# A change to a kernel

A Trainium2 kernel in raw Bass. Each change is traced through the code before it is run; then its result is given, and at the end why.

## The inputs

From the reference program:

~~~python
D_MODEL = 1024
BATCH = 1
SEQ = 512
DEPTH = 1
DEC_BATCH = 1
DEC_SEQ = 64
PAST_LEN = 1024
CHUNK = 64
EPS = 1e-6
WINDOW = 128
A_HEADS = 8
A_KV_HEADS = 2
A_HEAD_DIM = 64
A_GROUP = A_HEADS // A_KV_HEADS
A_WIDTH = A_HEADS * A_HEAD_DIM
A_KV_WIDTH = A_KV_HEADS * A_HEAD_DIM
B_HEADS = 4
B_KEY_DIM = 128
B_VAL_DIM = 128
B_KEY_WIDTH = B_HEADS * B_KEY_DIM
B_WIDTH = B_HEADS * B_VAL_DIM
MIX_WIDTH = A_WIDTH + B_WIDTH
N_IN = A_WIDTH + 2 * A_KV_WIDTH + 2 * B_KEY_WIDTH + 2 * B_WIDTH
N_GROUPS = 4
EXPERTS_PER_GROUP = 4
N_EXPERTS = N_GROUPS * EXPERTS_PER_GROUP
TOP_K = 2
D_EXPERT = 256
kernel_name = "hybrid_swa_sink_hgrn2_hmoe_stream_step"
_drawn_inputs = setup_inputs
def setup_inputs(seed: int = 0) -> dict:
    key = jax.random.key(seed)
    ks = jax.random.split(key, 24)
    f32 = jnp.float32
    w_hist = min(WINDOW, PAST_LEN)
    nrm = lambda k, shape, scale: jax.random.normal(k, shape, f32) * scale
    return {
        "x_prompt": nrm(ks[0], (BATCH, SEQ, D_MODEL), 1.0),
        "x_sample": nrm(ks[1], (DEC_BATCH, DEC_SEQ, D_MODEL), 1.0),
        "cache_k": nrm(ks[2], (DEPTH, DEC_BATCH, w_hist, A_KV_HEADS, A_HEAD_DIM), 1.0),
        "cache_v": nrm(ks[3], (DEPTH, DEC_BATCH, w_hist, A_KV_HEADS, A_HEAD_DIM), 1.0),
        "state_hgrn": nrm(ks[4], (DEPTH, DEC_BATCH, B_HEADS, B_KEY_DIM, B_VAL_DIM), 0.5),
        "norm1_g": 1.0 + nrm(ks[5], (DEPTH, D_MODEL), 0.05),
        "w_in": nrm(ks[6], (DEPTH, D_MODEL, N_IN), D_MODEL ** -0.5),
        "attn_sink": nrm(ks[7], (DEPTH, A_HEADS), 0.5),
        "lower_bounds": nrm(ks[8], (DEPTH + 1, B_KEY_WIDTH), 0.1),
        "hgrn_norm_g": 1.0 + nrm(ks[9], (DEPTH, B_WIDTH), 0.05),
        "w_o": nrm(ks[10], (DEPTH, MIX_WIDTH, D_MODEL), MIX_WIDTH ** -0.5),
        "norm2_g": 1.0 + nrm(ks[11], (DEPTH, D_MODEL), 0.05),
        "w_router_group": nrm(ks[12], (DEPTH, D_MODEL, N_GROUPS), D_MODEL ** -0.5),
        "b_router_group": nrm(ks[13], (DEPTH, N_GROUPS), 0.01),
        "w_router_expert": nrm(ks[14], (DEPTH, N_GROUPS, D_MODEL, EXPERTS_PER_GROUP), D_MODEL ** -0.5),
        "b_router_expert": nrm(ks[15], (DEPTH, N_GROUPS, EXPERTS_PER_GROUP), 0.01),
        "w_gate": nrm(ks[16], (DEPTH, N_EXPERTS, D_MODEL, D_EXPERT), D_MODEL ** -0.5),
        "w_up": nrm(ks[17], (DEPTH, N_EXPERTS, D_MODEL, D_EXPERT), D_MODEL ** -0.5),
        "w_down": nrm(ks[18], (DEPTH, N_EXPERTS, D_EXPERT, D_MODEL), D_EXPERT ** -0.5),
        "final_norm_g": 1.0 + nrm(ks[19], (D_MODEL,), 0.05),
    }
def setup_inputs(seed=0):
    import zlib
    import numpy as np
    out = dict(_drawn_inputs(seed))
    spreads = {}
    factors = {'attn_sink': 5.756, 'b_router_group': 4.888, 'b_router_expert': 8.0}
    for name, (base, spread) in spreads.items():
        noise = np.random.default_rng([zlib.crc32(name.encode()), seed]).standard_normal(out[name].shape)
        drawn = base * np.exp(spread * noise) if base else spread * noise
        out[name] = __import__('jax').numpy.asarray(drawn.astype(out[name].dtype))
    for name, factor in factors.items():
        out[name] = (out[name] * factor).astype(out[name].dtype)
    return out
~~~

## The kernel

This version passes the check below. Parts that the changes do not touch are left out, as marked.

~~~python
from contextlib import ExitStack
import numpy as np
import concourse.bass as bass
from concourse import mybir
ALU = mybir.AluOpType
ACT = mybir.ActivationFunctionType
AX = mybir.AxisListType
F32 = mybir.dt.float32
F32R = mybir.dt.float32r
I32 = mybir.dt.int32
P = 128
D = 1024
KC = D // P
# ... lines 14 to 18 left out
NCHUNK = TOK // CHUNK
# ... lines 20 to 34 left out
AHEAD = UNROLL
# ... lines 36 to 43 left out
EARLY = NCHUNK + 2
# ... lines 45 to 57 left out
def program(nc, io):
    ctx = ExitStack()
    with ctx:
# ... lines 61 to 95 left out
        before = place("before", [P, NT, NE])
# ... lines 97 to 261 left out
            sem(n) for n in ("out_ready", "x2_ready", "ssq2_ready", "rstd2_ready", "h2_ready"))
        h2_stored = sems("h2_stored", NT)
        h2_turned, h2T_act, h2T_dve, logits_ready, logits_taken = (
            sem(n) for n in ("h2_turned", "h2T_act", "h2T_dve", "logits_ready", "logits_taken"))
        route_diff, route_exp, picks_ready, rank_ready, hot_ready, slots_ready = (
            sem(n) for n in ("route_diff", "route_exp", "picks_ready", "rank_ready", "hot_ready", "slots_ready"))
        over_hot_ready, over_slots_ready, over_ready = (
            sem(n) for n in ("over_hot_ready", "over_slots_ready", "over_ready"))
        k_stored, v_stored = sem("k_stored"), sem("v_stored")
        table_ready, steer_ready, xg_clear = sem("table_ready"), sem("steer_ready"), sem("xg_clear")
        expert_in, down_in = sems("expert_in", UNROLL), sems("down_in", UNROLL)
        gathered, stored = sems("gathered", UNROLL), sems("stored", 2)
        col_copied, dma_cleared = sem("col_copied"), sem("dma_cleared")
        x_turned_a, x_turned_b, xT_act, xT_dve, gu_ready, silu_ready, hh_ready = (
            sem(n) for n in ("x_turned_a", "x_turned_b", "xT_act", "xT_dve", "gu_ready", "silu_ready", "hh_ready"))
        hh_turned, hhT_ready, y_ready, y_act, y_dve = (
            sem(n) for n in ("hh_turned", "hhT_ready", "y_ready", "y_act", "y_dve"))
        gu_hi_done, gu_lo_done, gates_ready = sem("gu_hi_done"), sem("gu_lo_done"), sem("gates_ready")
        pair_in = [sems(f"pair_in{i}_", NT) for i in range(2)]
        sum_ready, ssq3_ready, rstd3_ready, final_ready = (
            sem(n) for n in ("sum_ready", "ssq3_ready", "rstd3_ready", "final_ready"))
        out_stored = sem("out_stored")
        groups = []
        for t in range(NT):
            groups.append(("f", t, "act"))
        groups += [("k", 0, "dve"), ("k", 1, "dve")]
        groups += [("v", 0, "act"), ("v", 1, "act")]
        groups += [("q", 2 * m, "dve") for m in range(GROUP)]
        first_filler = len(groups)
        groups += [("q", 2 * m + 1, "dve") for m in range(GROUP)]
        groups += [("i", t, "act") for t in range(NT)]
        groups += [("b", i, "dve") for i in range(2 * BH)]
        groups += [("g", t, "act") for t in (NT - 1, 0, 1, 2, 3)]
        ring_of = {"f": 0, "k": 1, "v": 1, "q": 2, "i": 3, "b": 4, "g": 5}
        emptied = {}
        count = {"act": 0, "dve": 0}
        for n, (_, _, who) in enumerate(groups):
            count[who] += 1
            emptied[n] = (who, count[who])
        last_of = {}
        for n, (kind, _, _) in enumerate(groups):
            last_of[ring_of[kind]] = n
        of_kind = {kind: [n for n, g in enumerate(groups) if g[0] == kind] for kind in ring_of}
        def wait_emptied(eng, kinds):
            for who, s in (("act", proj_act), ("dve", proj_dve)):
                last = [emptied[n][1] for k in kinds for n in of_kind[k] if emptied[n][0] == who]
                if last:
                    eng.wait_ge(s, max(last))
        late_q = of_kind["q"][GROUP:]
        slots = [late_q[0:2], late_q[2:4]] + [[n] for n in of_kind["i"]] + [of_kind["b"][2 * m:2 * m + 2] for m in range(BH)] + \
                [[n] for n in of_kind["g"]]
        assert len(slots) >= NCHUNK + 2
        def w_slot(k):
            return wo_raw if k == len(W_GROUPS) + 1 else ring[:, k % RING, :, :]
        def w_loaded(k):
            return 48 if k >= len(W_GROUPS) else 16
        def w_columns(k):
            return W_GROUPS[k][1] if k < len(W_GROUPS) else 512
        def w_high(k, c):
            if k >= len(W_GROUPS):
                return wo_chunks[(k - len(W_GROUPS)) * KC + c]
            return w_hi[k % RING][:, c, 0:w_columns(k)]
        def w_raw(k, c):
            raw = w_slot(k)[:, c, 0:w_columns(k)]
            if k < len(W_GROUPS) and W_GROUPS[k][0] == Q0:
                return raw.rearrange("p (b m d) -> p m b d", b=KV, m=GROUP)
            return raw
        def w_low(k):
            return w_lo_q if k < len(W_GROUPS) and W_GROUPS[k][0] == Q0 else w_lo[k % RING]
        def w_split(k, v):
            if k < len(W_GROUPS) and W_GROUPS[k][0] == Q0:
                return v.rearrange("p (m b d) -> p m b d", b=KV, m=GROUP)
# ... lines 334 to 340 stand in the diff
        out_half = kf[0:DEC, 0, :]
        def half_home(n):
            return {"f": logf, "i": vf, "g": gg}[groups[n][0]][0:DEC, NT - 1, :]
        def bank(b, n=512):
            return ps[:, b, 0:n]
        def turned_bank(t):
            return 0 if t == NT - 1 else 2
        def rank_cols(t):
            return ps[:, 6, (t - NT + 1) * NE:(t - NT + 2) * NE] if t >= NT - 1 else ps[:, 4, t * NE:(t + 1) * NE]
        def tok(t):
            return slice(t * P, t * P + rows_of(t))
        first = 0
        block = ctx.enter_context(nc.Block())
        @block.sync
        def _(sp):
            def store_out(t):
                sp.wait_ge(final_ready, t + 1)
                dst = io["y_p"][tok(t), :] if t < PROMPT_TILES else io["y_s"]
                sp.dma_start(dst, pair[0:rows_of(t), t, 0:D]).then_inc(out_stored, 16)
            def w_group(k):
                if k < len(W_GROUPS):
                    a, n = W_GROUPS[k]
                    sp.dma_start(w_slot(k)[:, :, 0:n],
                                 io["w_in"][:, a:a + n].rearrange("(c p) n -> p c n", p=P)).then_inc(w_in[k], 16)
                else:
                    cols = slice(512 * (k - len(W_GROUPS)), 512 * (k - len(W_GROUPS)) + 512)
                    att = io["w_o"][0:HEADS * HD, cols].rearrange("(b m d) n -> b d m n", b=KV, m=GROUP)
                    for b in range(KV):
                        sp.dma_start(w_slot(k)[b * HD:(b + 1) * HD, 0:GROUP, :], att[b]).then_inc(w_in[k], 16)
                    sp.dma_start(w_slot(k)[:, GROUP:KC, :],
                                 io["w_o"][HEADS * HD:, cols].rearrange("(h p) n -> p h n", p=P)).then_inc(w_in[k], 16)
            sp.dma_start(g1_rows, io["g1"].rearrange("(c p) -> c p", p=P)).then_inc(gains_in, 16)
            for t in range(NT):
                src = io["x_p"][tok(t), :] if t < PROMPT_TILES else io["x_s"]
                sp.dma_start(x_first[0:rows_of(t), t, :], src).then_inc(x_in[t], 16)
                if t == 0:
                    for part in range(2):
                        rows = slice(part * KC // 2, (part + 1) * KC // 2)
                        sp.dma_start(w_slot(0)[:, rows, :], io["w_in"][:, F0:F0 + BW].rearrange(
                            "(c p) n -> p c n", p=P)[:, rows, :]).then_inc(w_first[part], 16)
                if t == 1:
                    sp.dma_start(lb_t[:, :], io["lower"].rearrange("a k -> (a k)").partition_broadcast(P)).then_inc(
                        lb_in, 16)
            w_group(1)
            for b in range(KV):
                sp.dma_start(sink_bc[b * CHUNK:(b + 1) * CHUNK, :],
                              io["sink"][b * GROUP:(b + 1) * GROUP].partition_broadcast(CHUNK)).then_inc(small_in, 16)
            sp.dma_start(ng_bc[:, :], io["ng"].partition_broadcast(P)).then_inc(small_in, 16)
            sp.dma_start(w_route[:, :, 0:NG], io["w_rg"].rearrange("(c p) g -> p c g", p=P)).then_inc(small_in, 16)
            for g in range(NG):
                sp.dma_start(w_route[:, :, NG + g * EPG:NG + (g + 1) * EPG],
                              io["w_re"][g].rearrange("(c p) e -> p c e", p=P)).then_inc(small_in, 16)
            sp.dma_start(b_route[:, 0:NG], io["b_rg"].partition_broadcast(P)).then_inc(small_in, 16)
            sp.dma_start(b_route[:, NG:NG + NE], io["b_re"].rearrange("g e -> (g e)").partition_broadcast(P)).then_inc(
                small_in, 16)
            sp.dma_start(kout[:, 0, :], io["cache_k"]).then_inc(ck_in, 16)
            sp.dma_start(V[:, 4, :], io["cache_v"]).then_inc(cv_in, 16)
            sp.dma_start(io["k_win_s"][0:CHUNK, :], io["cache_k"][CHUNK:WINDOW, :]).then_inc(out_stored, 16)
            sp.dma_start(io["v_win_s"][0:CHUNK, :], io["cache_v"][CHUNK:WINDOW, :]).then_inc(out_stored, 16)
            for k in range(RING, len(W_GROUPS) + 2):
                sp.wait_ge(proj_ready, last_of[min(k - RING, len(W_GROUPS) - 2)] + 1)
                w_group(k)
                if k == 3:
                    sp.wait_ge(v_ready, NT)
                    sp.dma_start(io["v_win_p"], V[:, PROMPT_TILES - 1, :]).then_inc(v_stored, 16)
                    sp.dma_start(io["v_win_s"][CHUNK:WINDOW, :], V[0:DEC, 5, :]).then_inc(v_stored, 16)
            sp.wait_ge(kout_ready, 1)
            sp.dma_start(io["k_win_p"], kout[:, 0, :]).then_inc(k_stored, 16)
            sp.dma_start(io["k_win_s"][CHUNK:WINDOW, :], kout[0:DEC, 1, :]).then_inc(k_stored, 16)
            sp.dma_start(g2_bc[:, :], io["g2"].partition_broadcast(P)).then_inc(gains_in, 16)
            sp.dma_start(s_sample[:, :].rearrange("k (h v) -> k h v", h=BH),
                         io["state"].rearrange("h k v -> k h v")).then_inc(s_in, 16)
# ... lines 413 to 478 left out
        def _(pool):
# ... lines 480 to 489 left out
            def rstd(which, t, n, scale, waited, signal, src=None, dst=None, rows=P):
                pool.wait_ge(waited, t + 1)
                src = stats[:, which, t:t + 1] if src is None else src
                dst = stats[:, which + 3, t:t + 1] if dst is None else dst
# ... lines 494 to 590 left out
            for s in range(UNROLL):
                following = s + 1 + AHEAD
                if s < UNROLL - 1:
                    pool.wait_ge(x_turned_b, s + 2)
                    gather(following % UNROLL, table_tok[:, following:following + 1])
# ... lines 596 to 628 left out
        def _(act):
# ... lines 630 to 673 left out
                    ins = act.activation(vT[:, t * HALF:(t + 1) * HALF], bank(b, HALF), ACT.Copy)
                elif kind == "i":
                    ins = act.activation(vf[0:rows_of(t), t, :], ps[0:rows_of(t), b, :], ACT.Copy, scale=scale)
                else:
                    ins = act.activation(gg[0:rows_of(t), t, :], ps[0:rows_of(t), b, :], ACT.Silu, scale=scale)
                ins.then_inc(proj_act, 1)
            first_squares(0)
            h_high(0)
            act.wait_ge(dve_consts, 1)
            high(0, 0, 4)
            high(0, 4, KC)
            h_high(1)
            first_squares(1)
            first_squares(2)
            act.wait_ge(lb_diff, 1)
            act.activation(lb_t[:, :], lb_t[:, :], ACT.Exp).then_inc(lb_exp, 1)
            h_high(2)
            for n in range(first_filler):
                if groups[n][2] == "act":
                    empty(n)
                kind, index, _ = groups[n]
                if kind == "f" and index < 2:
                    h_high(3 + index)
                    first_squares(3 + index)
                if (kind, index) == ("f", 2):
                    high(1, 0, KC)
                if kind == "v":
                    high(2, index * KC // 2, (index + 1) * KC // 2)
                if (kind, index) == ("q", 2):
                    act.wait_ge(v_turned, 1)
                    for tile in range(PROMPT_TILES):
                        act.activation(V[:, tile, :], ps[:, 7, tile * P:(tile + 1) * P], ACT.Copy,
                                       scale=stats[:, 3, tile:tile + 1]).then_inc(v_ready, 1)
                    act.activation(V[0:DEC, 5, :], ps[0:DEC, 6, 0:KVW], ACT.Copy,
                                   scale=stats[0:DEC, 3, NT - 1:NT]).then_inc(v_ready, 1)
                if (kind, index) == ("q", 4):
                    high(3, 0, KC)
                if groups[n][0] == "k" and groups[n][1] == 1:
                    for t in range(NT):
                        act.wait_ge(f_ready, t + 1)
                        act.activation(logf[0:rows_of(t), t, :], logf[0:rows_of(t), t, :], ACT.Ln).then_inc(logf_ready, 1)
            def exps(c):
                lo, hi, _, _ = window(c)
                par = c % 2
                act.wait_ge(negm_ready, c + 1)
                act.activation(small[:, 3, par, :], small[:, 2, par, :], ACT.Exp)
                for m in range(GROUP):
                    last = act.activation(s_buf[:, par, m, lo:hi], s_buf[:, par, m, lo:hi], ACT.Exp,
                                          bias=small[:, 1, par, m:m + 1], accum_out=small[:, 4, par, m:m + 1])
                last.then_inc(exp_done, 1)
            def pt_before(c):
                act.wait_ge(p_turned, c + 1)
                act.wait_ge(pv_done, c - 1)
                act.activation(pt[:, c % 2, 0, :], bank(4), ACT.Copy).then_inc(pt_act, 1)
            def cum_exps(t):
                r = rows_of(t)
                qin, kin, qex, _, kdec, _ = hgrn_buffers(t)
                act.wait_ge(cum_ready, t + 1)
                if t:
                    act.wait_ge(rec_sum, t)
                cums = ps[:, 2:4, :].rearrange("p b (h w t) -> p (b h) w t", h=2, w=2)
                act.activation(qin[:, :, 0:r], cums[:, :, 0, 0:r], ACT.Exp).then_inc(cum_exp, 1)
                act.activation(kin[:, :, 0:r], cums[:, :, 0, 0:r], ACT.Exp, scale=-1.0).then_inc(cum_exp, 1)
                act.activation(qex[:, :, 0:r], cums[:, :, 1, 0:r], ACT.Exp).then_inc(cum_exp, 1)
                act.activation(kdec[0:r, :, :], ps[0:r, 5, :].rearrange("p (h k) -> p h k", h=BH),
                               ACT.Exp).then_inc(cum_exp, 1)
            def rec_squares(t):
                r = rows_of(t)
                act.wait_ge(rec_sum, t + 1)
                for h in range(BH):
                    cols = slice(h * BK, (h + 1) * BK)
                    last = act.activation(logf[0:r, t, cols], ps[0:r, 5, cols], ACT.Square,
# ... lines 746 to 754 stand in the diff
                for n in fill:
                    if groups[n][2] == "act":
                        empty(n)
                if has_before(s - 1) and s - 1 < NCHUNK:
                    pt_before(s - 1)
                if s < NCHUNK:
                    exps(s)
                if s in splits:
                    high(*splits[s])
            def second_norm(t):
                act.wait_ge(x2_ready, 2 * t + 2)
                r = rows_of(t)
                if t >= 2:
                    act.wait_ge(h2_stored[t - 2], 16)
                    act.wait_ge(h2_turned, t - 1)
                act.activation(h2[0:r, t % 2, :], x[0:r, t, :], ACT.Square,
                               accum_out=stats[0:r, 1, t:t + 1]).then_inc(ssq2_ready, 1)
            def h2T_half(t):
                act.wait_ge(h2_turned, t + 1)
                act.activation(h2T[:, 0:512], bank(turned_bank(t)), ACT.Copy).then_inc(h2T_act, 1)
            def mix_high(t):
                r = rows_of(t)
                act.wait_ge(rec_turned, t + 1)
                act.activation(mix_hi[:, BH:KC, 0:r], bank(6).rearrange("p (h t) -> p h t", h=BH)[:, :, 0:r],
                               ACT.Copy).then_inc(mix_hi_done, 1)
                act.activation(mix_hi[:, 0:BH, 0:r], mixT[:, 0:BH, tok(t)], ACT.Copy).then_inc(mix_hi_done, 1)
            def logf_high(t):
                r = rows_of(t)
                act.wait_ge(cum_ready, t)
                act.activation(logf_parts[0:r, 0, :], logf[0:r, t, :], ACT.Copy).then_inc(logf_ready, 1)
            for t in range(1, NT):
                mix_high(t - 1)
                if t == 1:
                    high(len(W_GROUPS), 6, KC)
                else:
                    second_norm(t - 2)
                cum_exps(t)
                if t < NT - 1:
                    logf_high(t + 1)
                if t == 1:
                    high(len(W_GROUPS) + 1, 0, KC)
                else:
                    h2T_half(t - 2)
                rec_squares(t)
            mix_high(NT - 1)
            second_norm(NT - 2)
            h2T_half(NT - 2)
            for half in range(2):
                act.wait_ge(out_ready, 2 * (NT - 1) + half + 1)
                if half:
                    act.wait_ge(x2_ready, 2 * (NT - 1) + 1)
                act.activation(out_half, ps[DEC:P, half, :], ACT.Copy).then_inc(half_copied, 1)
            second_norm(NT - 1)
            h2T_half(NT - 1)
            def x_high(s, half):
                act.wait_ge((x_turned_a, x_turned_b)[half], s + 1)
                act.activation(xT_hi[:, 4 * half:4 * half + 4, :], bank(1 + half).rearrange("p (c t) -> p c t", c=4),
                               ACT.Copy).then_inc(xT_act, 1)
            def gu_high(slot, first, last):
                for q in range(first, last):
                    act.activation(gu_hi[slot % 2][:, :, 2 * q:2 * q + 2, :], we_gu[slot][:, :, 2 * q:2 * q + 2, :],
                                   ACT.Copy).then_inc(gu_hi_done, 1)
            act.wait_ge(expert_in[0], 32)
            gu_high(0, 0, KC // 2)
            act.wait_ge(route_diff, 1)
            act.activation(rb[:, :, :], rb[:, :, :], ACT.Exp).then_inc(route_exp, 1)
            x_high(0, 0)
            x_high(0, 1)
            act.wait_ge(expert_in[1], 32)
            gu_high(1, 0, KC // 2)
            act.sem_inc(y_act, 2)
            def first_of_next(i, half):
# ... lines 827 to 832 left out
            def split_ahead(slot, i, half):
# ... lines 834 to 837 left out
                elif slot == UNROLL - 1 and i is first:
# ... lines 839 to 869 left out
        def _(dve):
# ... lines 871 to 888 left out
            def low(k, first, last):
                n = w_columns(k)
                for c in range(first, last):
                    dve.wait_ge(w_hi_done, KC * k + c + 1)
                    out, hi = w_split(k, w_low(k)[:, c, 0:n]), w_split(k, w_high(k, c)).bitcast(F32)
                    if k < len(W_GROUPS) and W_GROUPS[k][0] == Q0:
                        for b in range(KV):
                            ins = dve.scalar_tensor_tensor(out[:, :, b, :], w_raw(k, c)[:, :, b, :], g1_col[:, c:c + 1],
                                                           hi[:, :, b, :], ALU.mult, ALU.subtract)
                    elif k < len(W_GROUPS):
                        ins = dve.scalar_tensor_tensor(out, w_raw(k, c), g1_col[:, c:c + 1], hi, ALU.mult, ALU.subtract)
                    else:
                        ins = dve.tensor_tensor(out, w_raw(k, c), hi, ALU.subtract)
                    ins.then_inc(w_lo_done, 1)
# ... lines 903 to 906 left out
            low(0, 0, KC)
# ... lines 908 to 938 left out
            low(1, 0, KC)
# ... lines 940 to 966 left out
            for n in range(first_filler):
                if groups[n][2] == "dve":
                    empty(n)
                if groups[n][:2] == ("k", 1):
                    gate_f(NT - 1)
                    low(2, 0, KC)
                if groups[n][:2] == ("q", 6):
                    low(3, 0, KC)
# ... lines 975 to 1084 left out
                dve.wait_ge(rstd2_ready, t + 1)
                if t == 0:
                    dve.wait_ge(gains_in, 32)
                if t >= 2:
                    dve.wait_ge(h2_stored[t - 2], 16)
                    dve.wait_ge(h2_turned, t - 1)
                dve.scalar_tensor_tensor(h2[0:r, t % 2, :], x[0:r, t, :], stats[0:r, 4, t:t + 1], g2_bc[0:r, :],
                                         ALU.mult, ALU.mult).then_inc(h2_ready, 1)
            def h2T_half(t):
                dve.wait_ge(h2_turned, t + 1)
                dve.tensor_copy(h2T[:, 512:1024], bank(turned_bank(t) + 1)).then_inc(h2T_dve, 1)
            def take_logits(t):
                r = rows_of(t)
                dve.wait_ge(logits_ready, t + 1)
                if t == 0:
                    dve.wait_ge(small_in, ALL_SMALL)
                    dve.wait_ge(consts, 2)
                    dve.wait_ge(k_stored, 32)
                    dve.memset(picks[rows_of(NT - 1):P, NT - 1, :, :], 0.0)
                dve.tensor_tensor(logits[0:r, t, :], ps[0:r, 7, 0:NG + NE], b_route[0:r, :],
                                  ALU.add).then_inc(logits_taken, 1)
            scratch = rt[:, :, :].rearrange("p a b -> p (a b)")
            def pick(t):
                r = rows_of(t)
                quads = logits[0:r, t, :].rearrange("p (k j) -> p k j", j=4)
                theirs = quads.unsqueeze(2).to_broadcast([r, 5, 4, 4])
                own = quads.unsqueeze(3).to_broadcast([r, 5, 4, 4])
                above, equal = (scratch[0:r, a * 80:a * 80 + 80].rearrange("p (k i j) -> p k i j", i=4, j=4)
                                for a in range(2))
                place_of = scratch[0:r, 160:180]
                group_is = scratch[0:r, 180:184]
                dve.wait_ge(logits_taken, t + 1)
                dve.tensor_tensor(above, theirs, own, ALU.is_gt)
                chain(dve.tensor_tensor(equal, theirs, own, ALU.is_equal))
                chain(dve.tensor_tensor(equal, equal, lower_j[0:r, :, :].unsqueeze(1).to_broadcast([r, 5, 4, 4]),
                                        ALU.mult))
                chain(dve.tensor_tensor(above, above, equal, ALU.add))
                chain(dve.tensor_reduce(place_of, above.rearrange("p k i j -> p (k i) j"), AX.X, ALU.add))
                chain(dve.tensor_scalar(group_is, place_of[:, 0:4], 0.0, None, ALU.is_equal))
                spread = group_is.unsqueeze(2).to_broadcast([r, NG, EPG])
                places = place_of[:, 4:20].rearrange("p (g e) -> p g e", g=NG)
                for i in range(2):
                    dve.scalar_tensor_tensor(picks[0:r, t, i, :].rearrange("p (g e) -> p g e", g=NG), places, float(i),
                                             spread, ALU.is_equal, ALU.mult)
                chain(dve.scalar_tensor_tensor(both[0:r, t, :].rearrange("p (g e) -> p g e", g=NG), places, 2.0,
                                               spread, ALU.is_lt, ALU.mult))
                if t == 0:
                    dve.tensor_copy(before[:, 1, :], both[:, 0, :]).then_inc(picks_ready, 1)
                elif t < NT - 1:
                    dve.tensor_tensor(before[:, t + 1, :], before[:, t, :], both[:, t, :],
                                      ALU.add).then_inc(picks_ready, 1)
                else:
                    dve.sem_inc(picks_ready, 1)
            def mark_blocks(t):
                r = rows_of(t)
                dve.tensor_tensor(block_hot[0:r, t, :, :, :],
                                  picks[0:r, t, :, :].unsqueeze(2).to_broadcast([r, 2, 2, NE]),
                                  slot_val[0:r, t, :, :].unsqueeze(3).to_broadcast([r, 2, 2, NE]), ALU.mult)
            def mark_slots(t):
                r = rows_of(t)
                mine = scratch[0:r, 0:2 * NE].rearrange("p (i e) -> p i e", i=2)
                dve.wait_ge(rank_ready, (NT - 2, NT - 1, NT + 1)[max(t - NT + 3, 0)])
                chain(dve.tensor_tensor(mine, picks[0:r, t, :, :],
                                        rank_cols(t)[0:r].unsqueeze(1).to_broadcast([r, 2, NE]), ALU.mult))
                chain(dve.tensor_reduce(rk[0:r, t, :], mine, AX.X, ALU.add))
                hot = slot_hot_a[0:r, t, :, :] if t < NT - 1 else slot_hot_b[0:r, :, :]
                dve.tensor_tensor(hot, iota_p[0:r, :].unsqueeze(1).to_broadcast([r, 2, P]),
                                  rk[0:r, t, :].unsqueeze(2).to_broadcast([r, 2, P]), ALU.is_equal).then_inc(hot_ready, 1)
            for s, fill in enumerate(slots):
                if s == EARLY + 1:
                    inner_and_states(0)
                    gain(1)
                if s == EARLY + 2:
# ... lines 1158 to 1163 stand in the diff
                    elif n in halved:
                        add_half(n)
                if s < NCHUNK:
                    softmax_head(s)
                if 1 <= s <= NCHUNK:
                    pt_with(s - 1)
                if 2 <= s < NCHUNK + 2:
                    take_o(s - 2)
                if s == EARLY:
                    chain(dve.memset(hgrn_buffers(0)[3], 0.0))
                    dve.wait_ge(kout_turned, 1)
                    chain(dve.tensor_copy(kout[:, 0, :], ps[:, 6, 0:P]))
# ... lines 1176 to 1182 stand in the diff
                r = rows_of(t)
                mix_lo_t = mix_lo[:, :, 0:r] if t < NT - 1 else mix_hi[:, :, DEC:P]
                dve.wait_ge(mix_hi_done, 2 * t + 1)
                dve.tensor_tensor(mix_lo_t[:, BH:KC, :], bank(6).rearrange("p (h t) -> p h t", h=BH)[:, :, 0:r],
                                  mix_hi[:, BH:KC, 0:r].bitcast(F32), ALU.subtract)
                dve.wait_ge(mix_hi_done, 2 * t + 2)
                dve.tensor_tensor(mix_lo_t[:, 0:BH, :], mixT[:, 0:BH, tok(t)], mix_hi[:, 0:BH, 0:r].bitcast(F32),
                                  ALU.subtract).then_inc(rec_taken, 1)
            def logf_low(t):
                r = rows_of(t)
                dve.wait_ge(logf_ready, NT + t - 1)
                dve.tensor_tensor(logf_parts[0:r, 1, :], logf[0:r, t, :], logf_parts[0:r, 0, :].bitcast(F32),
                                  ALU.subtract).then_inc(f_ready, 1)
            for t in range(1, NT):
                if t >= 2:
                    add_out(t - 2, 1)
                mix_low(t - 1)
                if t == 1:
                    low(len(W_GROUPS), 6, KC)
                    dve.wait_ge(proj_ready, len(groups))
                    chain(dve.memset(hgrn_buffers(1)[3], 0.0))
                operands(t)
                if t == 1:
                    low(len(W_GROUPS) + 1, 0, 4)
                else:
                    make_h2(t - 2)
                inner_and_states(t)
                if t == 1:
                    low(len(W_GROUPS) + 1, 4, KC)
                else:
                    h2T_half(t - 2)
                add_out(t - 1, 0)
                if t < NT - 1:
                    logf_low(t + 1)
                if t >= 2:
                    take_logits(t - 2)
                normed(t)
                if t < NT - 1:
                    gain(t + 1)
                if t >= 2:
                    pick(t - 2)
            add_out(NT - 2, 1)
            mix_low(NT - 1)
            make_h2(NT - 2)
            for t in range(NT - 2):
                mark_blocks(t)
            h2T_half(NT - 2)
            add_out(NT - 1, 0)
            for t in range(NT - 2):
                mark_slots(t)
            take_logits(NT - 2)
            pick(NT - 2)
            mark_blocks(NT - 2)
            add_out(NT - 1, 1)
            make_h2(NT - 1)
            mark_slots(NT - 2)
            h2T_half(NT - 1)
            take_logits(NT - 1)
            pick(NT - 1)
            mark_blocks(NT - 1)
            mark_slots(NT - 1)
            dve.wait_ge(slots_ready, 1)
            dve.tensor_scalar(table_tok[:, 0:NE], ps[:, 5, NE:2 * NE], float(NOWHERE // 2), None,
                              ALU.add).then_inc(table_ready, 1)
            dve.tensor_scalar(table[:, 0:NE], ps[:, 5, 0:NE], float(NOWHERE), None, ALU.add).then_inc(table_ready, 1)
            dve.wait_ge(rank_ready, NT + 1)
            dve.tensor_copy(rank_v[:, 0:NT - 1, :], ps[:, 4, 0:(NT - 1) * NE].rearrange("p (t e) -> p t e", e=NE))
            dve.tensor_copy(rank_v[:, NT - 1:NT + 1, :], ps[:, 6, 0:2 * NE].rearrange("p (t e) -> p t e", e=NE))
            top_g = scratch[:, 0:NT]
            tops = scratch[:, 8:8 + 2 * NT].rearrange("p (t i) -> p t i", i=2)
            chain(dve.tensor_reduce(top_g, logits[:, :, 0:NG], AX.X, ALU.max))
            dve.tensor_tensor(rb[:, :, 0:4], logits[:, :, 0:NG], top_g.unsqueeze(2).to_broadcast([P, NT, 4]), ALU.subtract)
# ... lines 1255 to 1343 left out
            def split_ahead(slot, i, half):
                if slot in (1, 2):
                    gu_low(slot + 1, UNROLL * i + slot + 1, 2 * half, 2 * half + 2)
                elif slot == UNROLL - 1 and i is first:
                    first_of_next(i, half)
                elif slot == UNROLL - 1:
                    with dve.If(i < turns - 1):
                        first_of_next(i, half)
            def take_y(i, slot):
                dve.wait_ge(y_ready, UNROLL * i + slot + 1)
                dve.wait_ge(stored[slot % 2], 16 * (2 * i + slot // 2 + 1))
                dve.tensor_copy(y[:, slot % 2, 512:1024], bank(5 + 2 * (slot % 2))).then_inc(y_dve, 1)
            def group_of_blocks(i):
                for slot in range(UNROLL):
                    s = UNROLL * i + slot
                    split_ahead(slot, i, 0)
                    dve.wait_ge(silu_ready, s + 1)
                    dve.tensor_tensor(hh[:, :], sg[:, :], ps[:, 0, FE:2 * FE], ALU.mult).then_inc(hh_ready, 1)
                    x_low(s + 1, 0)
                    x_low(s + 1, 1)
                    if slot < UNROLL - 1:
                        split_ahead(slot, i, 1)
                    dve.wait_ge(hh_turned, s + 1)
                    dve.tensor_copy(hhT[:, slot % 2, :, :], ps[:, 3, 0:2 * P].rearrange("p (c t) -> p c t", c=2)
                                    ).then_inc(hhT_ready, 1)
                    if i is first and slot in (0, 3):
                        (weights if slot == 0 else steering)()
                    if slot == UNROLL - 1:
                        split_ahead(slot, i, 1)
                    if slot:
                        take_y(i, slot - 1)
                    if i is first and slot == 1:
                        over_marks()
                take_y(i, UNROLL - 1)
            group_of_blocks(first)
            over_table()
            dve.wait_ge(steer_ready, 1)
            turns = dve.value_load(steer[0:1, 0:1], min_val=NE // UNROLL, max_val=BLOCKS // UNROLL)
            with dve.Fori(1, turns) as i:
                group_of_blocks(i)
            def weigh(t):
                r = rows_of(t)
                for i in range(2):
                    dve.wait_ge(pair_in[i][t], 16)
                    dve.scalar_tensor_tensor(x[0:r, t, :], pair[0:r, t, i * D:(i + 1) * D], gates[0:r, i, t:t + 1],
                                             x[0:r, t, :], ALU.mult, ALU.add).then_inc(sum_ready, 1)
                    dve.wait_ge(sum_ready, 2 * t + i + 1)
            def final(t):
                r = rows_of(t)
                dve.wait_ge(rstd3_ready, t + 1)
                dve.scalar_tensor_tensor(pair[0:r, t, 0:D], x[0:r, t, :], stats[0:r, 5, t:t + 1], gf_bc[0:r, :],
                                         ALU.mult, ALU.mult).then_inc(final_ready, 1)
            dve.wait_ge(gates_ready, 1)
            weigh(0)
            weigh(1)
            for t in range(2, NT):
                weigh(t)
                final(t - 2)
            final(NT - 2)
            final(NT - 1)
        @block.tensor
        def _(pe):
            def turn_x(t):
                r = rows_of(t)
                pe.wait_ge(x_in[t], 16)
                if t >= 3:
                    pe.wait_ge(hT_dve, t - 2)
                for c in range(KC):
                    b = 2 + 2 * (t % 3) + c // 4
                    last = pe.transpose(ps[:, b, (c % 4) * P:(c % 4) * P + r], x_first[0:r, t, c * P:(c + 1) * P],
                                        ident[0:r, 0:r])
                last.then_inc(turned, 1)
            def project(n, following=None):
                kind, i, _ = groups[n]
                k = ring_of[kind]
                if n >= 2:
                    who, v = emptied[n - 2]
                    pe.wait_ge(proj_act if who == "act" else proj_dve, v)
                fresh = i == 0 and kind != "v"
# ... lines 1423 to 1429 stand in the diff
                    if kind in "fig":
                        cols = slice(0, 512)
                        h_parts = (hT_hi[:, c, tok(i)], h_lo(c)[:, tok(i)])
                        w_parts = (hi[:, c, cols], lo[:, c, cols])
                        out = ps[0:rows_of(i), b, 0:cols.stop - cols.start]
                        stationary, moving = h_parts, w_parts
                    else:
                        m, half = ("kv".index(kind), i) if kind in "kv" else (i // 2, i % 2)
                        cols, toks = slice(m * P, (m + 1) * P), slice(half * HALF, (half + 1) * HALF)
                        stationary = (hi[:, c, cols], lo[:, c, cols])
                        moving = (hT_hi[:, c, toks], h_lo(c)[:, toks])
                        out = bank(b, HALF)
                    if n in halved:
                        if c:
                            pe.matmul(out, hT_both[:, c, 0:DEC], moving[1], start=False, stop=False)
                        last = pe.matmul(ps[:, b, :], hT_both[:, c, :], moving[0], start=c == 0, stop=c == KC - 1)
                        if c == 0:
                            pe.matmul(out, hT_both[:, c, 0:DEC], moving[1], start=False, stop=False)
                        continue
                    pe.matmul(out, stationary[0], moving[0], start=c == 0, stop=False)
                    pe.matmul(out, stationary[0], moving[1], start=False, stop=False)
                    last = pe.matmul(out, stationary[1], moving[0], start=False, stop=c == KC - 1)
                last.then_inc(proj_ready, 1)
            def stay_busy(n, b=7):
                for _ in range(n):
                    pe.matmul(ps[:, b, 0:P], ident[:, :], ident[:, :], start=True, stop=True)
            pe.wait_ge(consts, 1)
            pe.wait_ge(gains_in, 16)
            pe.transpose(ps[:, 1, 0:KC], g1_rows, ident[0:KC, 0:KC]).then_inc(turned, 1)
            turn_x(0)
            stay_busy(8)
            for t in range(NT):
                pe.wait_ge(hT_dve, t + 1)
                project(t, t + 1 if t < NT - 1 else None)
            pe.wait_ge(ck_in, 16)
            pe.wait_ge(hT_dve, NT)
            pe.wait_ge(dve_consts, 2)
            for t in range(NT):
                r = rows_of(t)
                at_row = ps[:, 6, tok(t)] if t < PROMPT_TILES else ps[:, 5, 0:r]
                pe.matmul(at_row, ones[0:r, :], pt_flat[0:r, t * P:t * P + r], start=True, stop=True)
            pe.transpose(ps[:, 7, 0:P], kout[:, 0, :], ident[:, :]).then_inc(cache_turned, 1)
            for n in range(NT, first_filler):
                project(n)
                if groups[n][:2] == ("q", 0):
                    pe.wait_ge(cache_taken, 1)
                    wait_emptied(pe, "v")
                    for t in range(PROMPT_TILES):
                        pe.transpose(ps[:, 7, t * P:(t + 1) * P], vT[:, tok(t)], ident[:, :])
                    pe.transpose(ps[0:DEC, 6, 0:P], vT[:, tok(NT - 1)], ident[:, :]).then_inc(v_turned, 1)
            def scores(c):
                lo, hi, _, start = window(c)
                pe.wait_ge(qbd_ready, KV * (c + 1))
                if c == 0:
                    wait_emptied(pe, "k")
                    pe.wait_ge(cache_taken, 1)
                else:
                    pe.wait_ge(scores_taken, c)
                for m in range(GROUP):
                    last = pe.matmul(ps[:, 2 + m // 2, (m % 2) * 2 * P + lo:(m % 2) * 2 * P + hi], qbd[:, c % 2, m, :],
                                     kT[:, start:start + hi - lo], start=True, stop=True)
                last.then_inc(scores_ready, 1)
            def turn_p(c):
                pe.wait_ge(p_ready, c + 1)
                if c == 1:
                    pe.wait_ge(dve_consts, 3)
                if c >= 1:
                    pe.wait_ge(pt_dve, c)
                if c >= 3:
                    pe.wait_ge(pt_act, c - 2)
                r = P if c % 2 else CHUNK
                for m in range(GROUP):
                    if has_before(c):
# ... lines 1503 to 1599 left out
            for s, fill in enumerate(slots):
                if s == EARLY:
# ... lines 1602 to 1613 left out
                if s == EARLY:
                    pe.wait_ge(kout_ready, 1)
                    inner(0)
                if s == EARLY + 1:
# ... lines 1618 to 1747 left out
            def group_of_blocks(i):
                for slot in range(UNROLL):
                    s = UNROLL * i + slot
                    following = (slot + 1) % UNROLL
# ... lines 1752 to 1761 left out
                    pe.wait_ge(gathered[following], 16 * (i + (slot + 1) // UNROLL + 1))
                    turn_half(following, 0, x_turned_a)
                    turn_half(following, 1, x_turned_b)
# ... lines 1765 to 1772 left out
                if i is first:
# ... lines 1774 to 1812 left out
~~~

## The check

Each version is built for the chip and then run in the instruction-level simulator with its race detector on. The run must end, and the outputs must be finite and agree with the reference within bounds. A version can fail by a data race, a semaphore race, a deadlock, NaN or inf, wrong values, a read of memory that it has not written, or a refusal by the build. The simulator fills memory that was never written with NaN and refuses most reads of bytes that still belong to an earlier tile.

## Change 1, to the kernel above

~~~diff
--- before.py
+++ after.py
@@ -334,7 +334,7 @@
             return v
         def h_lo(c):
             return (hT_lo_a, hT_lo_b)[c // (KC // 2)][:, c % (KC // 2), :]
-        splits = {3: (4, 0, 4), 4: (4, 4, KC), 8: (5, 0, 4), 9: (5, 4, KC),
+        splits = {3: (4, 0, 4), 4: (4, 4, KC), 7: (5, 0, 4), 8: (5, 4, KC),
                   EARLY + 2: (len(W_GROUPS), 0, 3), EARLY + 3: (len(W_GROUPS), 3, 6)}
         halved = [n for n, (kind, t, _) in enumerate(groups) if kind in "fig" and t == NT - 1]
         assert rows_of(NT - 1) == DEC and 2 * DEC == P
@@ -746,9 +746,10 @@
                                           accum_out=osq[0:r, h:h + 1])
                 last.then_inc(osq_ready, 1)
             for s, fill in enumerate(slots):
-                if s == EARLY:
+                if s == EARLY - 1:
                     wait_emptied(act, "b")
                     act.activation(qf[:, :, :], qf[:, :, :], ACT.Silu).then_inc(qf_ready, 1)
+                if s == EARLY:
                     cum_exps(0)
                 if s == EARLY + 2:
                     rec_squares(0)
@@ -1158,6 +1159,8 @@
                     normed(0)
                 if 1 <= s <= NCHUNK:
                     softmax_tail(s - 1)
+                    if s - 1 in splits:
+                        low(*splits[s - 1])
                 for n in fill:
                     if groups[n][2] == "dve":
                         empty(n)
@@ -1176,7 +1179,7 @@
                     dve.tensor_copy(kout[0:DEC, 1, :], ps[0:DEC, 6, P:2 * P]).then_inc(kout_ready, 1)
                     operands(0)
                     gain(0)
-                if s in splits:
+                if s in splits and s >= EARLY:
                     low(*splits[s])
             chain(dve.memset(logits[:, :, :], 0.0))
             def mix_low(t):
@@ -1423,7 +1426,7 @@
                 b = n % 2
                 hi, lo = w_hi[k % RING], w_low(k)
                 for c in range(KC):
-                    if c == 5 and following is not None:
+                    if c == (2 if n else 5) and following is not None:
                         turn_x(following)
                     if fresh:
                         pe.wait_ge(w_lo_done, KC * k + c + 1)
~~~

### Trace

1. Hunks in order.
- Hunk 1: `splits` keys 8, 9 become 7, 8: `high(5, ...)` on ScalarE and `low(5, ...)` on VectorE move earlier; they touch `w_hi[5 % RING]`, `w_lo[5 % RING]`, `w_hi_done`, `w_lo_done`.
- Hunk 2: ScalarE `wait_emptied(act, "b")` and the `qf` Silu (`qf_ready`) move from slot EARLY to EARLY - 1; `cum_exps(0)` stays.
- Hunks 3 and 4: VectorE `low(*splits[k])` for k < EARLY moves from the end of slot k to slot k+1, before that slot's `empty(n)`.
- Hunk 5: `turn_x(following)` moves from c = 5 to c = 2 for n ≥ 1; banks `2 + 2 * (t % 3) + c // 4`, `hT_dve`, `turned`.

2. Constants. Tokens 512 + 64 = 576, NT = 5, NCHUNK = 9, EARLY = 11, GROUP = 4, BH = 4. Groups: f 0-4, k 5-6, v 7-8, q 9-12, `first_filler` 13, late q 13-16, i 17-21, b 22-29, g 30-34 (t = 4, 0, 1, 2, 3). Slots: 0 [13,14], 1 [15,16], 2-6 i [17]..[21], 7 [22,23], 8 [24,25], 9 [26,27], 10 [28,29], 11 [30], 12-15 [31]..[34]. `last_of`: ring 3 is 21, ring 4 is 29. The ring value is not printed. In the passing code `high(3, ...)` runs at ("q", 4) and `low(2, ...)` at k1; q has its own `w_lo_q`, which suggests RING = 2. Then `w_group(5)` waits `proj_ready >= last_of[3] + 1 = 22`, the end of slot 6.

3. Hunk 1, ScalarE. `high(5, 0, 4)` now ends slot 7. Does it overwrite `w_hi[1]` while i projections still read it? Group 21 is the last reader, and ScalarE's `empty(21)` in slot 6 follows that projection; the load of ring 5 is itself held behind `proj_ready >= 22`. The body of `high` and of `empty` is left out. The `w_hi_done` order is unchanged: ring 4 (slots 3, 4), ring 5 (7, 8), ring 6 (13, 14). Could waiting for the load block it? The load needs only projection 21, which depends on nothing in slot 7.

4. Hunks 3 and 4, VectorE. Keys 3, 4, 7, 8 run at s = 4, 5, 8, 9, all inside `1 <= s <= 9`. Keys 13, 14 pass `s >= 11` and run as before. No split is dropped or doubled; `w_lo_done` counts 33-40 then 41-48 in order. Key 8 at the old place 9 would have needed s = 10 and been lost, which the shift avoids. TensorE needs `w_lo_done >= 33..40` at group 22 (slot 7); VectorE supplies them in slots 4, 5, waiting only on `w_hi_done` from ScalarE slots 3, 4. Group 30 has i = 4, so `fresh` is false there; group 31 waits for 41-48, supplied by slot 9.

5. Group 30 reads ring 5 without the `fresh` wait. What orders it after `low(5, ...)`? `project(30)` waits `emptied[28]` on `proj_dve`; VectorE's `empty(28)` is in slot 10, after `low(5, 4, 8)` in slot 9, now even one group of instructions earlier than the old end of slot 9. The order is no weaker than before. Overwrite of `w_lo[1]`: `low(5, 0, 4)` waits `w_hi_done >= 41`, which follows projection 21 through step 3. For `low(4, ...)` into `w_lo[0]`, the `w_hi_done` waits travel with it and the move is later.

6. Hunk 2. At s = 10 ScalarE first waits `proj_dve` for `empty(29)`, which VectorE runs in slot 10. Is there a cycle? VectorE before `empty(29)` runs `softmax_tail` only up to s = 9, which needs `exps(8)` from ScalarE slot 8; `pt_with(8)` and `take_o(7)` are in slot 9. TensorE's projections 28, 29 wait `emptied[26]`, `emptied[27]`, VectorE slot 9. ScalarE's own slot 10 work is empty: fill 28, 29 belongs to "dve", `s - 1 = 9 < 9` is false so no `pt_before`, `exps` needs s < 9, and key 10 is not in `splits`. So no ScalarE instruction lay between the old and new positions; the stream is identical, and the hunk changes nothing.

7. Hunk 5. `project(1, 2)` turns tile 2 into banks 6, 7; `project(2, 3)` tile 3 into banks 2, 3 after `hT_dve >= 1`; `project(3, 4)` tile 4 into banks 4, 5 after `hT_dve >= 2`. The outer loop has already waited `hT_dve >= t + 1`, so the previous contents are taken. Projection outputs sit in bank `n % 2`, so the transposes clear no bits of the open group. `stay_busy` on bank 7 is earlier on TensorE, and the Trainium skill, TensorE: Matmul & The Clock Gate, states that matmuls complete in program order. `turned` increments keep their order.

8. Weighing. No count changes and no cycle appears. The riskiest new access is the earlier overwrite of ring slot 1 by `high(5, 0, 4)`, closed by `sp.wait_ge(proj_ready, last_of[...] + 1)` = 22 and ScalarE's `empty(21)`. The version is expected to pass.

Verdict before the run: it passes the check (chance of passing: 85 in 100).

### Result

The version passed the check. It also gave the right result on a Trainium2 chip.

## Why change 1 passed

A near version read memory that it had not written, or went out of bounds:

~~~text
RuntimeError: Attempt to read data for sbuf tensor w_lo1_106 (id: 63) accessed memory that's potentially conflicting with
  - ring_88 (line 68, 
~~~

From that version to this one:

~~~diff
--- before.py
+++ after.py
@@ -335,5 +335,5 @@
         def h_lo(c):
             return (hT_lo_a, hT_lo_b)[c // (KC // 2)][:, c % (KC // 2), :]
-        splits = {3: (4, 0, 4), 4: (4, 4, KC), 8: (5, 0, 4), 9: (5, 4, KC),
+        splits = {3: (4, 0, 4), 4: (4, 4, KC), 7: (5, 0, 4), 8: (5, 4, KC),
                   EARLY + 2: (len(W_GROUPS), 0, 3), EARLY + 3: (len(W_GROUPS), 3, 6)}
         halved = [n for n, (kind, t, _) in enumerate(groups) if kind in "fig" and t == NT - 1]
~~~

The fragile place is the moved VectorE call `if s - 1 in splits: low(*splits[s - 1])`. It sits under `if 1 <= s <= NCHUNK`, and NCHUNK is 9, so it serves keys up to 8. The remaining call, `if s in splits and s >= EARLY`, serves keys from 11. The rule comes from the code: a key of 9 or 10 gets no `low`.

The keys `7: (5, 0, 4), 8: (5, 4, KC)` run at s = 8 and 9, so all eight chunks of `w_lo[k % RING]` for k = 5 are written before VectorE's `empty(28)` in slot 10. `project(30)` is not `fresh` and relies on its wait for `emptied[n - 2]`.

The near version kept `9: (5, 4, KC)`, so chunks 4 to 7 were never written for k = 5. The message names a read of `w_lo1_106` over bytes belonging to `ring_88`. The reader is likely `lo[:, c, cols]` in `project(30)` at c = 4, with `w_lo1` likely placed over the ring slot that `w_group(5)` refilled; that placement is not printed. In the original kernel, `if s in splits` ran in every slot and covered key 9. The near version on a chip: not run.

The trace in hindsight. The forecast was right. Step 4 decided it: key 9 "would have needed s = 10 and been lost". Step 8 ranked the earlier `high(5, 0, 4)` as riskiest; the near version failed on the dropped `low` instead.



Step 2 guessed RING = 2 from `w_lo_q`; the name `w_lo1` for k = 5 and `range(RING, ...)` after `w_group(1)` fit that guess. Steps 3, 5 and 8 rested on the left-out bodies of `high` and `empty` and on unprinted buffer placement. The simulator pass and the chip run settle those doubts for this version.

To carry over. When a call keyed on a loop index moves under another guard or shifts by one slot, list every key with the slot where it now runs and confirm that each still falls inside exactly one guard.
